# A transformer forward pass with several attention forms and feed-forward layers

A Trainium2 kernel in Tile, and a series of changes to it. Each change is traced through the code, then its result is given.

The kernel traces 256 tokens as two tiles of 128 through feed-forward blocks, a recurrent layer, latent attention and layers that mix `nsa` and `moba` attention. Most steps load weights by DMA into `raw`. `nc.scalar.copy` and a subtraction split them into high and low parts, and `mm3` adds three matmuls per product into a PSUM bank. Attention is cut into jobs placed by `at` on a counter of matmul columns; `poll`, called from `mm3`, traces jobs as they fall due, and `until` pulls them forward. Tile supplies all semaphores, so the written order matters through the pools: tiles of one tag take slots in the order of their first writes.

## The inputs

The reference program's inputs, by name, type and shape:

~~~text
x: float32 [1, 256, 1024]
p: float32 [2, 1, 256, 256]
positions: int32 [1, 256]
norm_gains: float32 [2, 4, 1024]
ffn_w_in: float32 [2, 2, 1024, 5632]
ffn_w_out: float32 [2, 2, 2816, 1024]
ple_w_gate: float32 [2, 1024, 1024]
ple_w_in: float32 [2, 256, 1024]
a_w_in: float32 [1, 1024, 4096]
a_lb_logits: float32 [2, 1024]
a_out_gain: float32 [1, 128]
a_w_out: float32 [1, 1024, 1024]
kv_norm_in: float32 [1024]
kv_w_down: float32 [1024, 320]
kv_latent_norm: float32 [256]
kv_w_up: float32 [256, 4096]
b_w_dq: float32 [1, 1024, 512]
b_q_norm: float32 [1, 512]
b_w_uq: float32 [1, 512, 3072]
b_w_out: float32 [1, 2048, 1024]
final_norm: float32 [1024]
c_2: float32 [1, 1024]
w_ada_2: float32 [2, 1024, 3072]
b_ada_2: float32 [2, 3072]
g_pre_2: float32 [2, 1024]
g_post_2: float32 [2, 1024]
w_in_2: float32 [2, 1024, 3864]
w_out_2: float32 [2, 1024, 1024]
pe_k_2: float32 [2, 32, 64]
pe_v_2: float32 [2, 32, 64]
w_ck1_2: float32 [2, 2048, 64]
w_ck2_2: float32 [2, 64, 64]
w_cv1_2: float32 [2, 2048, 64]
w_cv2_2: float32 [2, 64, 64]
~~~

## The kernel

This version passes the check below. Parts that the changes do not touch are left out, as marked.

~~~python
import math
from contextlib import ExitStack, contextmanager
import numpy as np
import concourse.bass as bass
import concourse.tile as tile
from concourse import bass_isa
from concourse import mybir
from concourse._compat import with_exitstack
F32 = mybir.dt.float32
F32R = mybir.dt.float32r
BF = mybir.dt.bfloat16
I32 = mybir.dt.int32
AF = mybir.ActivationFunctionType
OP = mybir.AluOpType
AX = mybir.AxisListType
D = 1024
FF = 2816
EPS = 1e-6
BIG = 2.0 ** 100
NEGM = -1e30
LAG = 1
AHEAD = 2
HPT = 60
READY, SOFT, TURNED, WINS, SPACE = 9600, 16000, 4000, 20000, 19000
AHEAD_OF = 150
INV_FREQ = [
    1065353216, 1061157137, 1058010522, 1054337179, 1050798235, 1047712803, 1043732615, 1040747895,
    1036831949, 1033475085, 1030116802, 1026341397, 1023510243, 1019364175, 1016180025, 1012562930,
    1008981770, 1005959600, 1001931932, 998911607, 995049016, 991652109, 988353832, 984533390,
    981668463, 977573004, 974350870, 970790693, 967166816, 964208661, 960132947, 957076594]
C_DIST, C_DISTC, C_OKC, C_INVF, C_SGN, C_ID, C_MASK, C_COLS = (
# ... lines 32 to 55 left out
class Step:
    __slots__ = ("load", "tok", "joint", "first", "grp")
    def __init__(self, load, tok, joint, first, grp):
        self.load, self.tok, self.joint, self.first, self.grp = load, tok, joint, first, grp
class Builder:
    def __init__(self, ctx, tc, a, stop=None):
        self.tc, self.nc, self.a, self.stop = tc, tc.nc, a, stop
        pool = lambda n, b, **k: ctx.enter_context(tc.tile_pool(name=n, bufs=b, **k))
        self.const = pool("const", 1)
        self.rawp = pool("raw", 3)
        self.whip = pool("whi", 7)
        self.wlop = pool("wlo", 7)
        self.t4p = pool("t4", 15)
        self.t2p = pool("t2", 5)
        self.h32p = pool("h32", 2)
        self.junkp = pool("junk", 1)
        self.t1p = pool("t1", 3)
        self.pp = pool("P", 4)
        self.ptp = pool("PT", 2)
        self.biasp = pool("bias", 2)
        self.smallp = pool("small", 12)
        self.miscp = pool("misc", 1)
        self.modp = pool("mod", 2)
        self.accp, self.attp = [pool(n, 4, space=bass.MemoryType.PSUM) for n in ("acc", "att")]
        self.steps, self.grp, self.ngrp, self.dq = [], None, 0, []
        self.clock, self.jobs, self.njobs, self.inside = 0, [], 0, False
        self.ss, self.r, self.src = {}, {}, {}
        self.setup()
    def t4(self, dt=F32, name="t4"):
        return self.t4p.tile([128, 1024], dt, name=name, tag="t4")
    def t4v(self, k, dt=F32, name="t4"):
        return self.t4(dt, name).rearrange("p (k n) -> p k n", k=k)
    def t4hl(self, name):
        return [self.t4v(4, F32R, name) for _ in range(2)]
    def t2(self, dt=F32, name="t2"):
        return self.t2p.tile([128, 512], dt, name=name, tag="t2")
    def t1(self, dt=F32, name="t1"):
        return self.t1p.tile([128, 256], dt, name=name, tag="t1")
    def prob(self):
        return self.pp.tile([128, 416], F32, name="P", tag="P")
    def small(self, n, name="sm"):
        return self.smallp.tile([128, 16], F32, name=name, tag="sm")[:, :n]
    def acc(self):
        return self.accp.tile([128, 512], F32, name="acc", tag="acc")
    def att(self):
        return self.attp.tile([128, 512], F32, name="att", tag="att")
    def tr(self):
        return self.attp.tile([128, 512], F32, name="tr", tag="att")
    def unit(self, parts, nk, n, order=None, spare=False, pool=False):
        nc = self.nc
        raw = self.rawp.tile([128, 2048], F32, name="raw", tag="raw")[:, :nk * n].rearrange("p (k n) -> p k n", k=nk)
        for view, ap in parts:
            nc.sync.dma_start(out=view(raw), in_=ap)
        if self.then:
            self.then()
            self.then = None
        per = max(1, 1024 // n)
        out = []
        for k in range(0, nk, per):
            m = min(per, nk - k)
            hl = [p.tile([128, 1024], F32R, name=g, tag=g)[:, :m * n].rearrange("p (k n) -> p k n", k=m)
                  for p, g in (((self.t4p, "t4"),) * 2 if spare else ((self.whip, "whi"), (self.wlop, "wlo")))]
            for src, dst in order or [(lambda r: r,) * 2]:
                x = src(raw[:, k:k + m])
                nc.scalar.copy(out=dst(hl[0]), in_=x)
                (nc.gpsimd if pool else nc.vector).tensor_tensor(out=dst(hl[1]), in0=x, in1=dst(hl[0]), op=OP.subtract)
            out += [[x[:, i] for x in hl] for i in range(m)]
        return out
    def kunit(self, w, k0, nk, c0, n, **how):
        ap = w[k0 * 128:(k0 + nk) * 128, c0:c0 + n].rearrange("(k p) n -> p k n", p=128)
        return self.unit([(lambda r: r, ap)], nk, n, **how)
    @staticmethod
    def cols(w, s):
        return [x[:, s] for x in w]
    def mm3(self, out, l, r, first, last):
        self.poll()
        self.clock += 3 * (r[0].free_size() + 32)
        for i, (x, y) in enumerate(((0, 0), (0, 1), (1, 0))):
            self.nc.tensor.matmul(out, lhsT=l[x], rhs=r[y], start=first and i == 0, stop=last and i == 2)
    def mm(self, out, l, r, start=True, stop=True):
        self.clock += 4 * r.free_size() * max(l.shape[0], 64) * max(l.free_size(), 64) // 128 ** 2
        self.nc.tensor.matmul(out, lhsT=l, rhs=r, start=start, stop=stop)
    def add(self, load=None, tok=None, joint=None, first=None):
        self.steps.append(Step(load, tok, joint, first, self.grp))
    @contextmanager
    def group(self, on=True):
        self.ngrp += 1
        keep, self.grp = self.grp, self.ngrp if on else self.grp
        yield
        self.grp = keep
    def later(self, fn, age=1):
        self.dq.append([age, fn])
    def at(self, cols, fn):
        self.njobs += 1
        self.jobs.append((self.clock + cols, self.njobs, fn))
    def run_job(self):
        job = min(self.jobs, key=lambda j: j[:2])
        self.jobs.remove(job)
        keep, self.inside = self.inside, True
        job[2]()
        self.inside = keep
    def poll(self):
        while not self.inside and self.jobs and min(j[0] for j in self.jobs) <= self.clock:
            self.run_job()
    def until(self, done):
        while not done():
            self.run_job()
    def event(self):
        due = [d for d in self.dq if d[0] <= 0]
        self.dq = [[d[0] - 1, d[1]] for d in self.dq if d[0] > 0]
        for _, fn in due:
            fn()
    def weave(self, main, extra):
        keep, self.steps = self.steps, []
# ... lines 170 to 175 left out
        for i, m in enumerate(ms):
            self.steps.append(m)
            while k < len(es) and (k + 1) * n <= (i + 1) * len(es) + n // 2:
                self.steps.append(es[k])
                k += 1
    def flush(self):
        st, W, wait = self.steps, {}, []
        n = len(st)
        def load(j):
            if j < n:
                W[j] = st[j].load() if st[j].load else None
        begun = set()
        def begin(j, t):
            if st[j].first and (j, t) not in begun:
                begun.add((j, t))
                st[j].first(t)
# ... lines 192 to 203 left out
        for i in range(n):
# ... lines 205 to 209 left out
            load(i + AHEAD)
            wait.append(i)
            last = g is not None and (i + 1 == n or st[i + 1].grp != g)
            while wait and (last or len(wait) > LAG) and (last or g is None or st[wait[0]].grp != g):
                if last and len(wait) == 1 and i + 1 < n:
                    begin(i + 1, 0)
                second()
        while wait:
            second()
        while self.dq:
# ... lines 220 to 222 left out
    def setup(self):
        nc, a, const = self.nc, self.a, self.const
        self.idt = const.tile([128, 128], F32, name="idt")
        nc.scalar.dma_start(out=self.idt, in_=a["consts"][:, C_ID:C_ID + 128])
        self.X = [const.tile([128, D], F32, name=f"X{t}") for t in range(2)]
        self.half = const.tile([128, 16], F32, name="half")
        nc.vector.memset(self.half, -0.5)
        self.gc, self.go = {}, {}
        self.columns("norm", (("norm_gains", "l j (k p) -> (l j k) p"),))
        self.hT = [const.tile([128, 8, 256], F32R, name=f"hT{s}") for s in range(2)]
        self.load_x(0)
        self.then = lambda: self.load_x(1)
# ... lines 235 to 238 left out
    def setup_rest(self):
        nc, a = self.nc, self.a
        self.C = self.const.tile([128, C_ID], F32, name="C")
# ... lines 242 to 247 left out
    def columns(self, name, rows):
# ... lines 249 to 257 left out
        self.gc[name] = self.const.tile([128, o], F32, name=name)
# ... lines 259 to 262 left out
    def stat(self, t, g, ss):
        junk = self.junkp.tile([128, 512], BF, name="junk", tag="junk")
        self.nc.scalar.activation(out=junk, in_=self.X[t][:, g * 512:(g + 1) * 512], func=AF.Square, scale=D ** -0.5,
                                  accum_out=ss[:, g:g + 1])
    def after(self, t, g, nxt):
# ... lines 268 to 300 left out
        if nxt == "final":
            self.later(lambda: nc.gpsimd.tensor_scalar(out=X, in0=X, scalar1=r, scalar2=1.0, op0=OP.mult, op1=OP.mult))
    def rsqrt(self, ss, w=1):
        nc = self.nc
        ms, r = self.small(w, "ms"), self.small(w, "rstd")
        if isinstance(ss, tuple):
            nc.vector.tensor_scalar(out=ms, in0=ss[0], scalar1=ss[1], scalar2=EPS, op0=OP.add, op1=OP.add)
        else:
            nc.vector.tensor_scalar(out=ms, in0=ss, scalar1=EPS, scalar2=None, op0=OP.add)
        nc.gpsimd.tensor_tensor(out=r, in0=ms, in1=self.half[:, :w], op=OP.pow)
        return r
    def rstd(self, src, n):
        junk, ss = self.junkp.tile([128, 512], BF, name="junk", tag="junk"), self.small(1, "ss")
        self.nc.scalar.activation(out=junk[:, :n], in_=src, func=AF.Square, scale=n ** -0.5, accum_out=ss)
        return self.rsqrt(ss)
    def put_T(self, t, src, nk, outs, shift=None):
        nc = self.nc
        for g in range(0, nk, 4):
# ... lines 319 to 322 left out
            for gains, dst in outs:
                h = self.h32p.tile([128, 512], F32, name="h32", tag="h32").rearrange("p (k n) -> p k n", k=4)[:, :m]
# ... lines 325 to 332 left out
    def hT_dst(self, g):
        return [x[:, g:g + 4] for x in self.hT]
    def split(self, src, dst):
        self.nc.scalar.copy(out=dst[0], in_=src)
        self.nc.vector.tensor_tensor(out=dst[1], in0=src, in1=dst[0], op=OP.subtract)
# ... lines 338 to 341 left out
    def tsl(self, v, k, t):
        return [x[:, k, t * 128:(t + 1) * 128] for x in v]
    def ffn(self, l, j, nxt, r=None):
# ... lines 345 to 347 left out
        S = {} if r is None else r
        def aT(k, t):
            return self.tsl(S["aT", k // 4], k % 4, t)
        def first(t):
            S["r", t] = self.norm(t, gains)
# ... lines 353 to 359 left out
        for c in range(6):
            n = 512 if c < 5 else 256
            nk = 1024 // n
            for k0 in range(0, 8, nk):
                def load(c=c, k0=k0, n=n, nk=nk):
                    parts = []
                    for g in range(2):
# ... lines 367 to 370 left out
                def tok(t, w, c=c, k0=k0, n=n, nk=nk):
                    if k0 == 0:
                        ps = [self.acc() for _ in range(2 * n // 512)]
                        S["ps", t] = ps, [ps[0][:, :n], ps[-1][:, -n:]]
                    banks, gu = S["ps", t]
                    for k in range(nk):
                        for g, ps in enumerate(banks):
                            self.mm3(ps, self.tsl(self.hT, k0 + k, t), self.cols(w[k], slice(g * 512, (g + 1) * 512)),
                                     k0 + k == 0, k0 + k == 7)
                    if k0 + nk == 8:
                        s, u = self.t2(name="sil"), self.t2(name="au")
                        with self.tc.high_priority(offset=60):
                            nc.scalar.activation(out=s[:, :n], in_=gu[0], func=AF.Silu, scale=S["r", t])
                            nc.vector.scalar_tensor_tensor(out=u[:, :n], in0=gu[1], scalar=S["r", t],
                                                           in1=s[:, :n], op0=OP.mult, op1=OP.mult)
                        self.later(lambda: put(t, c, u, n // 128))
# ... lines 387 to 389 left out
    def residual(self, f, nxt="plain"):
        def fin(t, ps):
            X = self.X[t]
# ... lines 393 to 401 left out
    def out_proj(self, nk, load, aT, fin, last=2):
        S = {}
        for kp in range(nk // 2):
            def tok(t, w, kp=kp):
                if kp == 0:
                    S[t] = [self.acc() for _ in range(2)]
                end = kp == nk // 2 - 1
                for g, k in ((0, 0), (0, 1), (1, 0), (1, 1)) if end else ((0, 0), (1, 0), (0, 1), (1, 1)):
                    self.mm3(S[t][g], aT(kp * 2 + k, t), self.cols(w[k], slice(g * 512, (g + 1) * 512)),
                                 kp == 0 and k == 0, end and k == 1)
                if end:
                    with self.tc.high_priority(offset=60):
                        fin(t, S[t])
            if kp == nk // 2 - last:
                self.ngrp += 1
            keep, self.grp = self.grp, self.ngrp if kp >= nk // 2 - last else self.grp
            self.add(lambda kp=kp: load(kp), tok)
            self.grp = keep
    def act_gemm(self, w, c0, n, fin, first=None, K=8, h=None, **how):
        S = {}
        h = h or (lambda k, t: self.tsl(self.hT, k, t))
        per = min(K, 2048 // n)
        k0 = 0
        while k0 < K:
            nk = min(per, K - k0)
            def tok(t, wt, k0=k0, nk=nk):
                if k0 == 0:
                    S[t] = self.acc()
                for k in range(nk):
                    self.mm3(S[t][:, :n], h(k0 + k, t), wt[k],
                             k0 + k == 0, k0 + k == K - 1)
                if k0 + nk == K:
                    with self.tc.high_priority(offset=60):
                        fin(t, S[t])
            self.add(lambda k0=k0, nk=nk: self.kunit(w, k0, nk, c0, n, **how), tok,
                     first=first if k0 == 0 else None)
            k0 += nk
    def ple(self, l, nxt):
        nc, a = self.nc, self.a
        S = {}
# ... lines 442 to 456 left out
        def tok_in(t, w):
            S["in", t] = self.t4(name="pin")
            ps = [self.acc() for _ in range(2)]
            for g in range(2):
# ... lines 461 to 463 left out
                nc.scalar.copy(out=S["in", t][:, s], in_=ps[g])
        def fin(g):
            def f(t, ps):
                s = slice(g * 512, (g + 1) * 512)
# ... lines 468 to 473 left out
        def first(t):
            S["r", t] = self.norm(t, gains)
# ... lines 476 to 479 left out
    def lower_bounds(self):
        nc = self.nc
        lb = self.lb = self.const.tile([128, 24], F32, name="lb")
# ... lines 483 to 493 left out
    def hgrn(self):
        nc, a = self.nc, self.a
        w = a["a_w_in"][0]
        S = {"v": {}, "sg": {}, "fqk": {}, "og": {}}
# ... lines 498 to 508 left out
        def fin_g(hg):
# ... lines 510 to 513 left out
            return f
        def feat(hg, h2, kind):
            def joint(wt):
                if kind == "f" and h2 == 0:
                    S["fqk"][hg] = [self.t4v(4, name=n) for n in ("F", "q", "k")]
                fqk = S["fqk"][hg]
                ps = self.acc()
                for i in range(2):
                    for k in range(8):
                        self.mm3(ps[:, i * 256:(i + 1) * 256], self.cols(wt[k], slice(i * 128, (i + 1) * 128)),
                                 [x[:, k] for x in self.hT], k == 0, k == 7)
                psv = ps.rearrange("p (h n) -> p h n", h=2)
                hs = slice(2 * h2, 2 * h2 + 2)
                if kind == "q":
                    nc.scalar.activation(out=fqk[1][:, hs], in_=psv, func=AF.Copy, scale=128.0 ** -0.5)
                    return
                nc.scalar.activation(out=fqk[0][:, hs], in_=psv, func=AF.Sigmoid)
                nc.scalar.activation(out=fqk[2][:, hs], in_=psv, func=AF.Sigmoid, scale=-1.0)
                lb = self.lb
                for i in range(2):
                    h = hg * 4 + 2 * h2 + i
                    nc.vector.tensor_scalar(out=fqk[0][:, 2 * h2 + i], in0=fqk[0][:, 2 * h2 + i],
                                            scalar1=lb[:, 8 + h:9 + h], scalar2=lb[:, h:h + 1],
                                            op0=OP.mult, op1=OP.add)
                    nc.vector.tensor_scalar(out=fqk[2][:, 2 * h2 + i], in0=fqk[2][:, 2 * h2 + i],
                                            scalar1=lb[:, 8 + h:9 + h], scalar2=None, op0=OP.mult)
            return joint
        def chain(hg):
            fqk = S["fqk"][hg]
            F, A, B = (x.rearrange("p h n -> p (h n)") for x in fqk)
# ... lines 544 to 547 left out
            def scores(t):
# ... lines 549 to 554 left out
                return ps
            def keep(t, ps, lev, wide=False):
                for b, r in enumerate(halves):
                    c = slice(0, 128) if wide and b == 0 else r
# ... lines 559 to 565 left out
            T = F
            coarse = {}
            for lev, m in enumerate((1, 2, 4, 8, 16, 32, 64)):
# ... lines 569 to 593 left out
                if m < 64:
                    T2 = self.t2(name="T")[:, :nb]
                    nc.vector.tensor_tensor(out=T2, in0=Tv[:, :, 0], in1=Tv[:, :, 1], op=OP.mult)
                    T = T2
# ... lines 598 to 645 left out
    def rope_tables(self):
# ... lines 647 to 656 left out
        for name, turn in (("cosT", 0.25), ("sinT", 0.0)):
            n, r = self.t2(name="turns")[:, :256], const.tile([128, 256], F32, name=name)
# ... lines 659 to 671 left out
        self.cosT, self.sinT = tabs
    def rope(self, ps, scale, dst):
        nc = self.nc
        q, w = self.t1(name="rope0"), self.t1(name="rope1")
# ... lines 676 to 681 left out
    def shared_kv(self):
        nc, a, const = self.nc, self.a, self.const
        S = {}
        kvT = {}
        self.ckvT = [const.tile([128, 2, 256], F32R, name=f"ckvT{s}") for s in range(2)]
        self.krT = const.tile([128, 256], F32, name="krT")
# ... lines 688 to 691 left out
        def first(t):
            S["r", t] = self.norm(t, self.gcol("norm_gains", 32, 8), more=[(self.gcol("kv_norm_in", 0, 8), dst)])
        def fin(t, ps):
            c = self.t2(name="ckv")
            nc.scalar.activation(out=c[:, :320], in_=ps[:, :320], func=AF.Copy, scale=S["r", t])
# ... lines 697 to 708 left out
        with self.group():
            self.act_gemm(a["kv_w_down"], 0, 320, fin, first=first, h=lambda k, t: self.tsl(kvT[k // 4 * 4], k % 4, t))
        return S
    def exps(self, ps, bias, P, rs, more=0):
        nc = self.nc
        mx = self.small(2, "mx")
        for t, s in enumerate((slice(0, 128), slice(128, 384))):
            o = s.start + (t + 1) * more
            nc.vector.tensor_tensor_reduce(out=P[:, s], in0=ps[:, o:o + s.stop - s.start], in1=bias[:, s], scale=-1.0,
                                           scalar=3e38, op0=OP.add, op1=OP.min, accum_out=mx[:, t:t + 1])
            nc.scalar.activation(out=P[:, s], in_=P[:, s], func=AF.Exp, scale=-1.0, bias=mx[:, t:t + 1],
                                 accum_out=rs[:, t:t + 1])
    def scaled(self, P, r):
        for t, s in enumerate((slice(0, 128), slice(128, 384))):
            self.nc.vector.tensor_scalar(out=P[:, s], in0=P[:, s], scalar1=r[:, t:t + 1], scalar2=None, op0=OP.mult)
    def softmax(self, ps, bias):
        P, rs, ri = self.prob()[:, :384], self.small(2, "rs"), self.small(2, "ri")
        self.exps(ps, bias, P, rs)
        self.nc.vector.reciprocal(out=ri, in_=rs)
        self.scaled(P, ri)
        return P
    def pT_of(self, P):
        nc = self.nc
        self.clock += 3 * 256
        pt = self.tr()[:, :384]
        for k in range(3):
            nc.tensor.transpose(pt[:, k * 128:(k + 1) * 128], P[:, k * 128:(k + 1) * 128], self.idt)
        PT = self.ptp.tile([128, 384], F32, name="PT", tag="PT")
        nc.scalar.copy(out=PT, in_=pt)
        return PT
    def mla(self):
        nc, a = self.nc, self.a
        S = {}
# ... lines 742 to 747 left out
        def first(t):
            S["r", t] = self.norm(t, gains)
# ... lines 750 to 756 left out
        def kv_up(g):
            def tok(t, w):
                if t == 0:
                    S["V", g] = self.t4(name="V").rearrange("p (t n) -> p t n", t=2)
                ps = self.acc()
                for k in range(2):
                    self.mm3(ps.rearrange("p (h n) -> p h n", h=4), self.tsl(self.ckvT, k, t),
                             [x.rearrange("p (h c n) -> p h c n", h=4, c=2)[:, :, 1] for x in w[k]], k == 0, k == 1)
                nc.vector.tensor_copy(out=S["V", g][:, t], in_=ps)
            def joint(w):
                KT = S["K", g] = self.t4(name="KT").rearrange("p (h n) -> p h n", h=4)
                for h2 in range(2):
                    ps = self.acc()
                    for i in range(2):
                        for k in range(2):
                            c = (2 * h2 + i) * 256
                            self.mm3(ps[:, i * 256:(i + 1) * 256], self.cols(w[k], slice(c, c + 128)),
                                     [x[:, k] for x in self.ckvT], k == 0, k == 1)
                    nc.vector.tensor_copy(out=KT[:, 2 * h2:2 * h2 + 2], in_=ps.rearrange("p (h n) -> p h n", h=2))
            return tok, joint
        def load_q(c0):
            src = lambda r: r.rearrange("p k (h n) -> p k h n", h=2)
            order = [(lambda r: src(r)[:, :, :, 0:128], lambda r: src(r[:, :, 0:256])),
                     (lambda r: src(r)[:, :, :, 128:192], lambda r: src(r[:, :, 256:384]))]
            ap = a["b_w_uq"][0][:, c0:c0 + 384].rearrange("(k p) n -> p k n", p=128)
            return self.unit([(lambda r: r, ap)], 4, 384, order)
        def q_up(g, h2):
            def joint(w):
                qT = self.t2(name="qT").rearrange("p (h n) -> p h n", h=2)
                ps = self.acc()
                for i in range(2):
                    for k in range(4):
                        self.mm3(ps[:, i * 256:(i + 1) * 256], self.cols(w[k], slice(i * 128, i * 128 + 128)),
                                 [x[:, k] for x in cqT], k == 0, k == 3)
                nc.scalar.activation(out=qT, in_=ps.rearrange("p (h n) -> p h n", h=2), func=AF.Copy, scale=scale)
                pr = self.acc()[:, :256]
                for k in range(4):
                    self.mm3(pr, self.cols(w[k], slice(256, 384)), [x[:, k] for x in cqT], k == 0, k == 3)
                qr = self.t1(name="qr")
                self.rope(pr, scale, qr)
                self.at(READY, lambda: attend(g, h2, qT, qr))
            return joint
        def attend(g, h2, qT, qr):
            KT, V = S["K", g], S["V", g]
# ... lines 801 to 808 left out
            with self.tc.high_priority(offset=AHEAD_OF):
                P = [self.softmax(p, S["mask"]) for p in ps]
            PT = []
            def turn():
                PT.extend(self.pT_of(p) for p in P)
                self.at(TURNED, out)
            def out():
                po = self.att().rearrange("p (h n) -> p h n", h=2)
                for i in range(2):
                    vs = slice((2 * h2 + i) * 128, (2 * h2 + i + 1) * 128)
                    self.mm(po[:, i], V[:, 0, vs], PT[i][:, 0:256], True, False)
                    self.mm(po[:, i, 128:], V[:, 1, vs], PT[i][:, 256:384], False, True)
                if h2 == 0:
                    S["o", g] = self.t4hl("oT")
                self.split(po, [x[:, 2 * h2:2 * h2 + 2] for x in S["o", g]])
                S["done", g * 2 + h2] = True
# ... lines 825 to 842 left out
    def ada_start(self):
        self.cs = self.const.tile([128, 8], F32, name="cs")
        self.nc.scalar.activation(out=self.cs, in_=self.gcol("c_2", 0, 8), func=AF.Silu)
        self.mod = {}
    def ada(self, l):
        nc, a = self.nc, self.a
        S = {}
        w = a["w_ada_2"][l]
        def load(c, kp):
# ... lines 852 to 857 left out
            raw = self.rawp.tile([128, 2048], F32, name="raw", tag="raw")
# ... lines 859 to 861 left out
        def joint(c, kp):
            def f(raw):
                s = S["acc"][c]
                for k in range(2):
                    nc.vector.scalar_tensor_tensor(out=s, in0=raw[:, k * 1024:(k + 1) * 1024],
                                                   scalar=self.cs[:, kp * 2 + k:kp * 2 + k + 1], in1=s,
                                                   op0=OP.mult, op1=OP.add)
            return f
        def total(c):
            tot = self.t4(name="tot")
            nc.gpsimd.partition_all_reduce(tot, S["acc"][c], 128, bass_isa.ReduceOp.add)
            if c == 2:
                GP = self.t4(name="GP")
# ... lines 875 to 878 left out
            col = S["col", c] = self.modp.tile([128, 8], F32, name=f"col{c}", tag=f"col{c}")
# ... lines 880 to 890 left out
    def bias(self, slope):
        b = self.biasp.tile([128, 416], F32, name="bias", tag="bias")[:, :414]
        self.nc.gpsimd.tensor_scalar(out=b, in0=self.C[:, C_DIST:C_DIST + 414], scalar1=-(2.0 ** -(slope + 1)),
                                     scalar2=1.0, op0=OP.mult, op1=OP.mult)
        return b
# ... lines 896 to 899 left out
    def layer2(self, l):
        nc, a = self.nc, self.a
        w, w_out = a["w_in_2"][l], a["w_out_2"][l]
        S = {}
# ... lines 904 to 907 left out
        def fin_vm(t, ps):
            if t == 0:
                S["vm"] = self.t4(name="vm").rearrange("p (t n) -> p t n", t=2)
            nc.vector.tensor_copy(out=S["vm"][:, t], in_=ps)
        self.ngrp += 1
        self.grp = self.ngrp
        self.act_gemm(w, 1024, 512, fin_vm, first=first)
        for k0, nk in ((0, 3), (3, 3), (6, 2)):
            def tok(t, wt, k0=k0, nk=nk):
                if k0 == 0:
                    S["vv", t] = self.acc()
                for k in range(nk):
                    self.mm3(S["vv", t][:, :304].rearrange("p (b n) -> p b n", b=2), self.tsl(self.hT, k0 + k, t),
                             [bass.AP(tensor=x.tensor, offset=x[:, 128:].offset, ap=[list(x.ap[0]), [256, 2], [1, 152]])
                              for x in wt[k]], k0 + k == 0, k0 + k == 7)
                if k0 == 6:
                    vv = S["v", t] = self.t2(name="vsw")
                    nc.vector.tensor_copy(out=vv[:, :304], in_=S["vv", t][:, :304])
                    gt = S["gt", t] = self.miscp.tile([128, 24], F32, name="gates", tag=f"gates{t}")
                    nc.scalar.activation(out=gt, in_=S["vv", t][:, 280:304], func=AF.Sigmoid)
            def joint(wt, k0=k0, nk=nk):
                if k0 == 0:
                    S["kk"] = [self.att() for _ in range(2)]
                for k in range(nk):
                    for i in range(2):
                        self.mm3(S["kk"][i][:, :256], self.cols(wt[k], slice(i * 256, i * 256 + 128)),
                                 [x[:, k0 + k] for x in self.hT], k0 + k == 0, k0 + k == 7)
                if k0 == 6:
                    keys = self.t4(name="keys")
                    S["keys"] = keys[:, :271], keys[:, 512:768]
                    for i in range(2):
                        nc.scalar.copy(out=S["keys"][i][:, -256:], in_=S["kk"][i][:, :256])
            self.add(lambda k0=k0, nk=nk: self.kunit(w, k0, nk, 2816, 536), tok, joint)
            if k0 == 0:
                self.grp = None
        def two(wt):
            ps = self.acc()
            for i in range(2):
                for k in range(8):
                    self.mm3(ps[:, i * 256:(i + 1) * 256], self.cols(wt[k], slice(i * 128, (i + 1) * 128)),
                             [x[:, k] for x in self.hT], k == 0, k == 7)
            return ps.rearrange("p (h n) -> p h n", h=2)
        def pair_unit(c0):
            parts, order = [], []
            for g in range(2):
                parts.append((lambda r, g=g: r[:, :, g * 128:(g + 1) * 128],
                              w[:, c0 + g * 256:c0 + g * 256 + 128].rearrange("(k p) n -> p k n", p=128)))
                order.append((lambda r, g=g: r[:, :, g * 128:(g + 1) * 128].rearrange("p k (i n) -> p k i n", i=2),
                              lambda r, g=g: r.rearrange("p k (i g n) -> p k i g n", g=2, i=2)[:, :, :, g]))
            return self.unit(parts, 8, 256, order)
        def load_cmp():
            S["w1"] = []
            w2 = S["w2"] = self.miscp.tile([128, 128], F32, name="w2", tag="w2")
            for b, (n1, n2) in enumerate((("w_ck1_2", "w_ck2_2"), ("w_cv1_2", "w_cv2_2"))):
                w1 = self.t4(name="w1").rearrange("p (j n) -> p j n", j=16)
                nc.scalar.dma_start(out=w1, in_=a[n1][l].rearrange("(j p) n -> p j n", p=128))
                S["w1"].append(w1)
                for i in range(2):
                    nc.scalar.dma_start(out=w2[b * 64:(b + 1) * 64, i * 64:(i + 1) * 64], in_=a[n2][l])
            return self.kunit(w, 0, 8, 2560, 256)
        def cmp(wt):
            ps = two(wt)
            wins = []
            for b, pe in enumerate(("pe_k_2", "pe_v_2")):
                KD = self.t4(name="KD")[:, :514].rearrange("p (g n) -> p g n", g=2)
                for g in range(2):
                    src = ps[g * 64:(g + 1) * 64, b]
                    nc.scalar.copy(out=KD[0:64, g, 1:257], in_=src)
                    nc.scalar.copy(out=KD[64:128, g, 0:256], in_=src)
                kv = KD[:, :, 1:257].rearrange("p g (i j two) -> p g i j two", i=16, two=2)[:, :, :, :, 0]
                W = self.t2(name="win").rearrange("p (a j g i) -> p a j g i", a=2, j=8, g=2)
                for h in range(2):
                    for g in range(2):
                        nc.vector.tensor_tensor(
                            out=W[:, h, :, g].rearrange("p j i -> p i j"), in0=kv[:, g],
                            in1=self.gcol(pe, l * 16 + 8 * h, 8)[:, None, :].to_broadcast([128, 16, 8]), op=OP.add)
                wins.append(W)
            self.at(WINS, lambda: hidden(wins))
        rows = [slice(b * 64, (b + 1) * 64) for b in range(2)]
        def hidden(wins):
# ... lines 988 to 993 left out
            u, z = [self.miscp.tile([128, 30], F32, name=n, tag=n) for n in ("gu", "gz")]
# ... lines 995 to 997 left out
            nc.vector.tensor_tensor(out=z, in0=z, in1=u, op=OP.mult)
            nc.scalar.activation(out=z, in_=z, func=AF.Tanh, scale=math.sqrt(2.0 / math.pi))
            nc.vector.tensor_scalar(out=z, in0=z, scalar1=1.0, scalar2=0.5, op0=OP.add, op1=OP.mult)
            nc.vector.tensor_tensor(out=z, in0=z, in1=u, op=OP.mult)
            self.at(TURNED, lambda: keys_of(z))
        def keys_of(z):
            pc = self.tr()
            w2 = S["w2"]
            self.mm(pc[:, :30], w2[0:64], z[0:64])
            for g, r in enumerate(rows):
                nc.vector.tensor_copy(out=S["keys"][0][r, :15], in_=pc[r, g * 15:(g + 1) * 15])
            pv = self.tr()
            for g in range(2):
                self.mm(pv[:15, g * 64:(g + 1) * 64], z[64:128, g * 15:(g + 1) * 15], w2[64:128, 0:64])
            vc = self.miscp.tile([16, 128], F32, name="vcmp", tag="vcmp")
            nc.vector.tensor_copy(out=vc[:15], in_=pv[:15, :128])
            S["cmp"] = vc
        self.add(load_cmp, None, cmp)
        def feat(name, h2, fn):
            def joint(wt):
                ps = two(wt)
                if h2 == 0:
                    fm[name] = self.t4v(4, name=name)
                fn(fm[name][:, 2 * h2:2 * h2 + 2], ps)
            return joint
        def ev_q(o, ps):
            nc.scalar.activation(out=o, in_=ps, func=AF.Copy, scale=0.125)
        def ev_k(o, ps):
            nc.vector.tensor_copy(out=o, in_=ps)
        def ev_z(o, ps):
            nc.scalar.activation(out=o, in_=ps, func=AF.Silu)
        def put_y(k, po, z):
            if k % 4 == 0:
                S["y", k // 4] = self.t4hl("yT")
            y = self.t1(name="y32")
            nc.vector.tensor_tensor(out=y, in0=po, in1=z, op=OP.mult)
            self.split(y, [x[:, k % 4] for x in S["y", k // 4]])
            S["done", k] = True
        def moba(i):
            self.until(lambda: ("turned", 7 if i < 2 else i - 2) in S)
            q, k = fm["qm"], fm["km"]
            PT = []
            ps = [self.att()[:, :384] for _ in rows]
            self.scores(ps, [q[r, i] for r in rows], [k[r, i] for r in rows])
            with self.tc.high_priority(offset=AHEAD_OF):
                P = [self.softmax(ps[h], self.bias(2 * i + h)) for h in range(2)]
            vs = [slice((2 * i + h) * 64, (2 * i + h + 1) * 64) for h in range(2)]
            def turn():
                PT.extend(self.pT_of(p) for p in P)
                S["turned", i] = True
                self.at(TURNED, out)
            def out():
                po = self.att()[:, :256]
                for h, r in enumerate(rows):
                    self.mm(po[r], S["vm"][:, 0, vs[h]], PT[h][:, 0:256], True, False)
                for h, r in enumerate(rows):
                    self.mm(po[r, 128:], S["vm"][:, 1, vs[h]], PT[h][:, 256:384], False, True)
                put_y(i, po, fm["zm"][:, i])
            self.at(SOFT, turn)
        def nsa(i):
            self.until(lambda: "cmp" in S and (i == 0 or ("turned", 3 + i) in S))
            q = fm["qn"]
            vc = S["cmp"]
            bias = [self.bias(4 * g + i) for g in range(2)]
            rs, ri = [[self.small(6, n) for _ in rows] for n in ("rs6", "ri6")]
            Ps = [[self.prob() for _ in range(2)] for _ in rows]
            Pcs = [P[0][:, 384:414].rearrange("p (t n) -> p t n", t=2) for P in Ps]
            for b in range(2):
                ps = [self.att() for _ in rows]
                more = 15 * (b == 0)
                self.scores(ps, [q[r, i] for r in rows], [S["keys"][b][r] for r in rows], more)
                with self.tc.high_priority(offset=AHEAD_OF):
                    if b == 0:
# ... lines 1071 to 1081 left out
            with self.tc.high_priority(offset=AHEAD_OF):
                for g in range(2):
                    nc.vector.reciprocal(out=ri[g], in_=rs[g])
                    nc.vector.tensor_tensor(out=ri[g][:, 4:6], in0=ri[g][:, 4:6], in1=self.C[:, C_OKC:C_OKC + 2],
                                            op=OP.mult)
# ... lines 1087 to 1091 left out
                    for b in range(2):
                        self.scaled(Ps[g][b], ri[g][:, 2 * b:2 * b + 2])
                    nc.vector.tensor_tensor(out=Pcs[g], in0=Pcs[g], in1=ri[g][:, 4:6, None].to_broadcast([128, 2, 15]),
                                            op=OP.mult)
            O = {}
            def turn(b):
                O[b] = [self.pT_of(Ps[g][b]) for g in range(2)]
                if b == 0:
                    pt = self.tr()[:15].rearrange("p (g n) -> p g n", g=2)
                    for g in range(2):
                        for t in range(2):
                            nc.tensor.transpose(pt[:, g, t * 128:(t + 1) * 128], Pcs[g][:, t], self.idt)
                    O["c"] = self.t2(name="PTc").rearrange("p (g n) -> p g n", g=2)[:15]
                    nc.scalar.copy(out=O["c"], in_=pt)
                self.at(TURNED, lambda: out(b))
            def out(b):
                if b == 0:
                    O["po"] = self.att()[:, :256]
                po, PT = O["po"], O[b]
                vs = [slice(b * 152 + g * 64, b * 152 + (g + 1) * 64) for g in range(2)]
                for g, r in enumerate(rows):
                    self.mm(po[r], S["v", 0][:, vs[g]], PT[g][:, 0:256], b == 0, False)
                for g, r in enumerate(rows):
                    self.mm(po[r, 128:], S["v", 1][:, vs[g]], PT[g][:, 256:384], False, False)
                if b == 0:
                    turn(1)
                    S["turned", 4 + i] = True
                    return
                for g, r in enumerate(rows):
                    self.mm(po[r], vc[:15, r], O["c"][:, g], False, True)
                put_y(4 + i, po, fm["zn"][:, i])
            self.at(2 * SOFT, lambda: turn(0))
        for h2 in range(2):
            for nm, c0, ev in (("qn", 2048, ev_q), ("zn", 3352, ev_z)):
                self.add(lambda c=c0 + h2 * 128: pair_unit(c), None, feat(nm, h2, ev))
            self.add(None, None, lambda _, h2=h2: [self.at(READY + i * SPACE, lambda i=i: nsa(2 * h2 + i)) for i in range(2)])
        for h2 in range(2):
            for nm, c0, ev in (("qm", 0, ev_q), ("km", 512, ev_k), ("zm", 1536, ev_z)):
                self.add(lambda c=c0 + h2 * 256: self.kunit(w, 0, 8, c, 256), None, feat(nm, h2, ev))
            self.add(None, None, lambda _, h2=h2: [self.at(READY + i * SPACE // 2, lambda i=i: moba(2 * h2 + i))
                                                   for i in range(2)])
        def load_out(kp):
            if kp < 2:
                parts = []
                for g in range(2):
                    o = 512 + g * 256 + kp * 128
                    parts.append((lambda r, g=g: r[g * 64:(g + 1) * 64], w_out[o:o + 128].rearrange("(k p) n -> p k n", p=64)))
                return self.unit(parts, 2, D)
            return self.kunit(w_out, kp * 2 - 4, 2, 0, D, spare=True)
        def fin(t, ps):
            ss, z = self.small(2, "ssy"), []
            for g in range(2):
                junk = self.junkp.tile([128, 512], BF, name="junk", tag="junk")
                nc.scalar.activation(out=junk, in_=ps[g], func=AF.Square, scale=D ** -0.5, accum_out=ss[:, g:g + 1])
                z.append(self.t2(name="z"))
                nc.vector.tensor_tensor(out=z[g], in0=ps[g], in1=self.mod[l][2][:, g * 512:(g + 1) * 512], op=OP.mult)
            r = self.rsqrt((ss[:, 0:1], ss[:, 1:2]))
            for g in range(2):
                X = self.X[t][:, g * 512:(g + 1) * 512]
                nc.vector.scalar_tensor_tensor(out=X, in0=z[g], scalar=r, in1=X, op0=OP.mult, op1=OP.add)
                self.after(t, g, "out" if l else "pre")
        def yT(k, t):
            self.until(lambda: ("done", (k + 4) % 8) in S)
            return self.tsl(S["y", 1 - k // 4], k % 4, t)
        self.out_proj(8, load_out, yT, fin, 4)
@with_exitstack
def kernel_body(ctx, tc, a, out, stop=None):
    b = Builder(ctx, tc, a, stop)
    b.out = out
    nc = tc.nc
    def done(name):
        if stop != name:
            return False
        b.flush()
        for t in range(2 if stop != "b1" else 0):
            nc.sync.dma_start(out=out[0, t * 128:(t + 1) * 128], in_=b.X[t])
        return True
    late = lambda f: (lambda: b.add(None, None, lambda _: f()))
    b.weave(lambda: b.ffn(0, 0, "pre"), lambda: [late(f)() for f in (b.setup_rest, b.lower_bounds)])
    if done("ffn00"):
        return
    b.hgrn()
# ... lines 1174 to 1198 left out
_INS = ['x', 'p', 'positions', 'norm_gains', 'ffn_w_in', 'ffn_w_out', 'ple_w_gate', 'ple_w_in', 'a_w_in',
# ... lines 1200 to 1202 left out
def kernel(**inputs):
# ... lines 1204 to 1210 left out
    for name, v in arrays.items():
        a[name[3:-5]] = nc.dram_tensor(name, v.shape, mybir.dt.from_np(v.dtype), kind="ExternalInput").ap()
    out = nc.dram_tensor("out_0_dram", (1, 256, D), F32, kind="ExternalOutput").ap()
# ... lines 1214 to 1218 left out
~~~

## The check

Each version is built for the chip and then run in the instruction-level simulator with its race detector on. The run must end, and the outputs must be finite and agree with the reference within bounds. A version can fail by a data race (a PSUM bank conflict among them), a semaphore race, a deadlock, NaN or inf, wrong values, a read of memory that it has not written, or a refusal by the build. The simulator fills memory that was never written with NaN and refuses most reads of bytes that still belong to an earlier tile. Tile gives a tile its slot at its first write; tiles of one tag take their slots in the order in which the code first writes them, while other ready work may be reordered; a deadlock over slots is found when the kernel is built.

## Change 1, to the kernel above

~~~diff
--- before.py
+++ after.py
@@ -76,7 +76,7 @@
         self.smallp = pool("small", 12)
         self.miscp = pool("misc", 1)
         self.modp = pool("mod", 2)
-        self.accp, self.attp = [pool(n, 4, space=bass.MemoryType.PSUM) for n in ("acc", "att")]
+        self.bankp = pool("bank", 8, space=bass.MemoryType.PSUM)
         self.steps, self.grp, self.ngrp, self.dq = [], None, 0, []
         self.clock, self.jobs, self.njobs, self.inside = 0, [], 0, False
         self.ss, self.r, self.src = {}, {}, {}
@@ -95,12 +95,14 @@
         return self.pp.tile([128, 416], F32, name="P", tag="P")
     def small(self, n, name="sm"):
         return self.smallp.tile([128, 16], F32, name=name, tag="sm")[:, :n]
+    def bank(self, name):
+        return self.bankp.tile([128, 512], F32, name=name, tag="bank")
     def acc(self):
-        return self.accp.tile([128, 512], F32, name="acc", tag="acc")
+        return self.bank("acc")
     def att(self):
-        return self.attp.tile([128, 512], F32, name="att", tag="att")
+        return self.bank("att")
     def tr(self):
-        return self.attp.tile([128, 512], F32, name="tr", tag="att")
+        return self.bank("tr")
     def unit(self, parts, nk, n, order=None, spare=False, pool=False):
         nc = self.nc
         raw = self.rawp.tile([128, 2048], F32, name="raw", tag="raw")[:, :nk * n].rearrange("p (k n) -> p k n", k=nk)
@@ -1034,7 +1036,6 @@
             self.split(y, [x[:, k % 4] for x in S["y", k // 4]])
             S["done", k] = True
         def moba(i):
-            self.until(lambda: ("turned", 7 if i < 2 else i - 2) in S)
             q, k = fm["qm"], fm["km"]
             PT = []
             ps = [self.att()[:, :384] for _ in rows]
~~~

The change replaces the separate "acc" and "att" PSUM pools of four with one eight-slot pool under the tag "bank", and removes the wait on "turned" at the start of moba. Two things are to be checked: whether "bank" tiles, first written in code order, always get a slot while open accumulators hold theirs, and whether moba's P tiles get slots while earlier P tiles await their transposes.

In the printed code the accumulators that stay open from step to step number at most four: two per token tile in `out_proj` and `ffn`, or two `S["vv", t]` with two `S["kk"]`. `O["po"]` adds one. Scores and `tr` banks are filled and read inside one job. A feature unit's accumulator with a slot needs no other bank for its remaining matmuls and its reader, so these can be placed ahead of a waiting tile. Five held of eight leave three.

`nsa` still waits for "turned", so its P tiles follow the previous transposes. A feature unit is 16 `mm3` of 864 columns, 13,824. From the step that schedules `nsa(3)`, counting the units' columns alone, that call is due at 28,600 and its `turn(0)` 32,000 later, while `moba(0)` is due at 51,072 and `moba(1)` at 60,572. Jobs' columns delay the mobas further, so at worst both wait for P with two score banks each. The other four banks serve one feature accumulator, `O["po"]` and two `tr`, so `nsa(3)` transposes and frees four P slots for the mobas' four tiles. `moba(2)` falls due at least 41,472 columns after `moba(0)`, whose own `turn` comes after 16,000.

Verdict: it passes the check.

Result: the version passed the check.

## Change 2, to the kernel above

~~~diff
--- before.py
+++ after.py
@@ -21,7 +21,7 @@
 LAG = 1
 AHEAD = 2
 HPT = 60
-READY, SOFT, TURNED, WINS, SPACE = 9600, 16000, 4000, 20000, 19000
+READY, SOFT, TURNED, WINS, NSA, MOBA = 9600, 16000, 4000, 20000, 26000, 14000
 AHEAD_OF = 150
 INV_FREQ = [
     1065353216, 1061157137, 1058010522, 1054337179, 1050798235, 1047712803, 1043732615, 1040747895,
@@ -78,7 +78,7 @@
         self.modp = pool("mod", 2)
         self.accp, self.attp = [pool(n, 4, space=bass.MemoryType.PSUM) for n in ("acc", "att")]
         self.steps, self.grp, self.ngrp, self.dq = [], None, 0, []
-        self.clock, self.jobs, self.njobs, self.inside = 0, [], 0, False
+        self.clock, self.pace, self.jobs, self.njobs, self.inside, self.held = 0, 0, [], 0, False, []
         self.ss, self.r, self.src = {}, {}, {}
         self.setup()
     def t4(self, dt=F32, name="t4"):
@@ -148,6 +148,10 @@
     def at(self, cols, fn):
         self.njobs += 1
         self.jobs.append((self.clock + cols, self.njobs, fn))
+    def paced(self, cols, space, fn):
+        t = max(cols, self.pace - self.clock)
+        self.at(t, fn)
+        self.pace = self.clock + t + space
     def run_job(self):
         job = min(self.jobs, key=lambda j: j[:2])
         self.jobs.remove(job)
@@ -155,6 +159,11 @@
         job[2]()
         self.inside = keep
     def poll(self):
+        if not self.inside:
+            due = [f for c, f in self.held if c()]
+            self.held = [h for h in self.held if not h[0]()]
+            for f in due:
+                self.at(0, f)
         while not self.inside and self.jobs and min(j[0] for j in self.jobs) <= self.clock:
             self.run_job()
     def until(self, done):
@@ -912,6 +921,8 @@
         self.ngrp += 1
         self.grp = self.ngrp
         self.act_gemm(w, 1024, 512, fin_vm, first=first)
+        self.grp = None
+        self.add(lambda: load_cmp(), None, lambda wt: cmp(wt))
         for k0, nk in ((0, 3), (3, 3), (6, 2)):
             def tok(t, wt, k0=k0, nk=nk):
                 if k0 == 0:
@@ -933,13 +944,9 @@
                         self.mm3(S["kk"][i][:, :256], self.cols(wt[k], slice(i * 256, i * 256 + 128)),
                                  [x[:, k0 + k] for x in self.hT], k0 + k == 0, k0 + k == 7)
                 if k0 == 6:
-                    keys = self.t4(name="keys")
-                    S["keys"] = keys[:, :271], keys[:, 512:768]
                     for i in range(2):
                         nc.scalar.copy(out=S["keys"][i][:, -256:], in_=S["kk"][i][:, :256])
             self.add(lambda k0=k0, nk=nk: self.kunit(w, k0, nk, 2816, 536), tok, joint)
-            if k0 == 0:
-                self.grp = None
         def two(wt):
             ps = self.acc()
             for i in range(2):
@@ -964,6 +971,8 @@
                 S["w1"].append(w1)
                 for i in range(2):
                     nc.scalar.dma_start(out=w2[b * 64:(b + 1) * 64, i * 64:(i + 1) * 64], in_=a[n2][l])
+            keys = self.t4(name="keys")
+            S["keys"] = keys[:, :271], keys[:, 512:768]
             return self.kunit(w, 0, 8, 2560, 256)
         def cmp(wt):
             ps = two(wt)
@@ -1012,13 +1021,13 @@
             vc = self.miscp.tile([16, 128], F32, name="vcmp", tag="vcmp")
             nc.vector.tensor_copy(out=vc[:15], in_=pv[:15, :128])
             S["cmp"] = vc
-        self.add(load_cmp, None, cmp)
         def feat(name, h2, fn):
             def joint(wt):
                 ps = two(wt)
                 if h2 == 0:
                     fm[name] = self.t4v(4, name=name)
                 fn(fm[name][:, 2 * h2:2 * h2 + 2], ps)
+                S[name, h2] = True
             return joint
         def ev_q(o, ps):
             nc.scalar.activation(out=o, in_=ps, func=AF.Copy, scale=0.125)
@@ -1047,6 +1056,9 @@
                 S["turned", i] = True
                 self.at(TURNED, out)
             def out():
+                if ("zm", i // 2) not in S:
+                    self.held.append((lambda: ("zm", i // 2) in S, out))
+                    return
                 po = self.att()[:, :256]
                 for h, r in enumerate(rows):
                     self.mm(po[r], S["vm"][:, 0, vs[h]], PT[h][:, 0:256], True, False)
@@ -1105,6 +1117,9 @@
                     nc.scalar.copy(out=O["c"], in_=pt)
                 self.at(TURNED, lambda: out(b))
             def out(b):
+                if b and ("zn", i // 2) not in S:
+                    self.held.append((lambda: ("zn", i // 2) in S, lambda: out(b)))
+                    return
                 if b == 0:
                     O["po"] = self.att()[:, :256]
                 po, PT = O["po"], O[b]
@@ -1121,15 +1136,29 @@
                     self.mm(po[r], vc[:15, r], O["c"][:, g], False, True)
                 put_y(4 + i, po, fm["zn"][:, i])
             self.at(2 * SOFT, lambda: turn(0))
-        for h2 in range(2):
-            for nm, c0, ev in (("qn", 2048, ev_q), ("zn", 3352, ev_z)):
-                self.add(lambda c=c0 + h2 * 128: pair_unit(c), None, feat(nm, h2, ev))
-            self.add(None, None, lambda _, h2=h2: [self.at(READY + i * SPACE, lambda i=i: nsa(2 * h2 + i)) for i in range(2)])
-        for h2 in range(2):
-            for nm, c0, ev in (("qm", 0, ev_q), ("km", 512, ev_k), ("zm", 1536, ev_z)):
-                self.add(lambda c=c0 + h2 * 256: self.kunit(w, 0, 8, c, 256), None, feat(nm, h2, ev))
-            self.add(None, None, lambda _, h2=h2: [self.at(READY + i * SPACE // 2, lambda i=i: moba(2 * h2 + i))
-                                                   for i in range(2)])
+        def unit(nm, h2):
+            c0, ev = dict(qn=(2048, ev_q), zn=(3352, ev_z), qm=(0, ev_q), km=(512, ev_k), zm=(1536, ev_z))[nm]
+            if nm[1] == "n":
+                load = lambda: pair_unit(c0 + h2 * 128)
+            else:
+                load = lambda: self.kunit(w, 0, 8, c0 + h2 * 256, 256)
+            self.add(load, None, feat(nm, h2, ev))
+        def attentions(fn, h2, space):
+            self.add(None, None, lambda _: [self.paced(READY, space, lambda i=i: fn(2 * h2 + i)) for i in range(2)])
+        unit("qn", 0)
+        attentions(nsa, 0, NSA)
+        unit("qn", 1)
+        attentions(nsa, 1, NSA)
+        unit("zn", 0)
+        unit("qm", 0)
+        unit("km", 0)
+        attentions(moba, 0, MOBA)
+        unit("zn", 1)
+        unit("zm", 0)
+        unit("qm", 1)
+        unit("km", 1)
+        attentions(moba, 1, MOBA)
+        unit("zm", 1)
         def load_out(kp):
             if kp < 2:
                 parts = []
@@ -1153,7 +1182,7 @@
         def yT(k, t):
             self.until(lambda: ("done", (k + 4) % 8) in S)
             return self.tsl(S["y", 1 - k // 4], k % 4, t)
-        self.out_proj(8, load_out, yT, fin, 4)
+        self.out_proj(8, load_out, yT, fin, 3)
 @with_exitstack
 def kernel_body(ctx, tc, a, out, stop=None):
     b = Builder(ctx, tc, a, stop)
~~~

The change moves the compression step and keys allocation earlier, reorders the feature units, paces nsa and moba, holds out until its gate exists, and passes 3 to out_proj. Two things are to be checked: whether PT and att tiles of a held out leave slots for later turns, and whether until always has a job to run while its condition depends on entries in held.

`moba`'s `out` tests ("zm", i // 2) before `self.att()`, so while held it keeps two PT tiles and no att bank. `nsa`'s `out` is held only for b = 1, with two PT tiles and `O["po"]`. `ptp` has two slots, so a later turn's two copies wait and keep two `tr` banks. With the moba's `po` that is three of four att slots. With `O["po"]` it is also three, and that second pass writes no new att tile. The awaited halves come from units that use the `acc` pool. `unit("zm", 0)` precedes `attentions(moba, 1, MOBA)`, so only one moba turn can stand behind a held `out`.

"turned" is set in `moba`'s `turn` and in `nsa`'s `out(0)`, and neither is ever held, so those waits need only queued jobs. `yT` waits for "done". Heads 4 to 7 need "zn", whose units are followed by more `mm3`, each polling outside a job. Heads 0 to 3 are asked for at kp 2 and 3, after kp 0's `mm3` has polled with every "zm" half present. Held entries are then queued, and no `out` is held again.

Verdict: it passes the check.

Result: the version passed the check.

## Change 3, on top of change 2

This one passes the check and is taken as given; a later change starts from it.

~~~diff
--- before.py
+++ after.py
@@ -168,6 +168,8 @@
             self.run_job()
     def until(self, done):
         while not done():
+            if not self.jobs:
+                self.poll()
             self.run_job()
     def event(self):
         due = [d for d in self.dq if d[0] <= 0]
@@ -1034,16 +1036,24 @@
         def ev_k(o, ps):
             nc.vector.tensor_copy(out=o, in_=ps)
         def ev_z(o, ps):
-            nc.scalar.activation(out=o, in_=ps, func=AF.Silu)
+            nc.scalar.activation(out=o, in_=ps, func=AF.Exp, scale=-1.0)
+            nc.vector.tensor_scalar(out=o, in0=o, scalar1=1.0, scalar2=None, op0=OP.add)
+            nc.vector.reciprocal(out=o, in_=o)
+            nc.vector.tensor_tensor(out=o, in0=ps, in1=o, op=OP.mult)
         def put_y(k, po, z):
-            if k % 4 == 0:
+            if ("y", k // 4) not in S:
                 S["y", k // 4] = self.t4hl("yT")
             y = self.t1(name="y32")
             nc.vector.tensor_tensor(out=y, in0=po, in1=z, op=OP.mult)
             self.split(y, [x[:, k % 4] for x in S["y", k // 4]])
             S["done", k] = True
+        def z_of(k):
+            prev = {4: None, 0: 7}.get(k, k - 1)
+            return (("zn", "zm")[k < 4], k % 4 // 2) in S and (prev is None or ("done", prev) in S)
+        def free(k):
+            need = {4: "cmp", 0: ("done", 7), 1: ("done", 7)}.get(k, ("done", k - 1 if k > 4 else k - 2))
+            return need in S
         def moba(i):
-            self.until(lambda: ("turned", 7 if i < 2 else i - 2) in S)
             q, k = fm["qm"], fm["km"]
             PT = []
             ps = [self.att()[:, :384] for _ in rows]
~~~

## Change 4, on top of change 2

~~~diff
--- before.py
+++ after.py
@@ -168,6 +168,8 @@
             self.run_job()
     def until(self, done):
         while not done():
+            if not self.jobs:
+                self.poll()
             self.run_job()
     def event(self):
         due = [d for d in self.dq if d[0] <= 0]
@@ -944,6 +946,8 @@
                         self.mm3(S["kk"][i][:, :256], self.cols(wt[k], slice(i * 256, i * 256 + 128)),
                                  [x[:, k0 + k] for x in self.hT], k0 + k == 0, k0 + k == 7)
                 if k0 == 6:
+                    keys = self.t4(name="keys")
+                    S["keys"] = keys[:, :271], keys[:, 512:768]
                     for i in range(2):
                         nc.scalar.copy(out=S["keys"][i][:, -256:], in_=S["kk"][i][:, :256])
             self.add(lambda k0=k0, nk=nk: self.kunit(w, k0, nk, 2816, 536), tok, joint)
~~~

The change makes until poll when jobs is empty, and allocates a second keys tile, rebinding S["keys"], in the joint at k0 == 6 while load_cmp's allocation stays. Two things are to be checked: whether until can always obtain a job while its condition is unmet, and whether the keys tile nsa's scores read has both its first 15 columns and its last 256 written.

"turned" is set in `moba`'s `turn` and in `nsa`'s `out(0)`, neither of which is ever held, so waits inside a job rest on queued jobs. Outside a job, `poll` now moves ready `held` entries when `jobs` is empty. The first place holds.

`load_cmp` binds `S["keys"]` to one tile. `cmp` queues `hidden` 20,000 columns later, and `hidden` queues `keys_of` 4,000 after that. `keys_of` alone writes columns 0 to 14, into whatever `S["keys"]` names then. The three steps after `cmp` charge 16 `mm3` of 3 * (304 + 32) = 1,008 and 16 of 864, 29,952 in all, or 26,928 if the first step's tok for one tile precedes `cmp`'s joint. With a poll at every `mm3`, `hidden` is at most 1,008 late, so `keys_of` is due by 25,008 plus `hidden`'s own columns, which move both sides.

Only after those matmuls does the joint at `k0 == 6` rebind `S["keys"]`. Its copies fill `[:, -256:]`, columns 15 to 270. `nsa(0)` passes `S["keys"][0]` with `more` = 15, so its scores read 15 columns of `keys` that nothing wrote and that still belong to an earlier t4 tile.

Verdict: it reads memory that it has not written, or goes out of bounds.

Result: the version read memory that it had not written, or went out of bounds.

~~~text
RuntimeError: Attempt to read data for sbuf tensor keys_10102 (id: 1591) accessed memory that's potentially conflicting with
  - t4_9501 (line 116, id: 1496)
~~~

## Change 5, on top of change 1

~~~diff
--- before.py
+++ after.py
@@ -1036,6 +1036,7 @@
             self.split(y, [x[:, k % 4] for x in S["y", k // 4]])
             S["done", k] = True
         def moba(i):
+            self.until(lambda: ("turned", 7 if i < 2 else i - 2) in S)
             q, k = fm["qm"], fm["km"]
             PT = []
             ps = [self.att()[:, :384] for _ in rows]
~~~

The change puts back, at the start of moba, the until on the "turned" key of an earlier nsa or moba, with the shared "bank" pool kept. Two things are to be checked: whether the jobs that set each awaited "turned" key are queued when until runs inside a job, and whether jobs run there first write their "bank" tiles in an order eight slots can serve.

`moba(0)` and `moba(1)` wait for ("turned", 7), which `nsa(3)` sets in `out(0)`. `nsa(3)` is due 28,600 columns after its scheduling step; `moba(0)` is due at least 3 * 13,824 + 9,600 = 51,072 after it. So `nsa(3)` has been traced, and its `turn(0)` is queued or past and queues `out(0)`. Should `until` meet `moba(1)` first, that call waits for the same key and needs nothing from the suspended one. `moba(2)` and `moba(3)` wait for keys 0 and 1. They are due at least 41,472 columns after their partners, whose `turn` is queued 16,000 after each. `nsa`'s own waits are those of the version it starts from.

Jobs run inside `until` write three `tr` banks for `turn(0)`, then `O["po"]`, then two `tr` for `turn(1)`. Each `tr` is read by a copy in the same job. The interrupted feature unit holds one `acc` bank, so the peak is five of eight. The moba's two score banks come after these transposes, so its P tiles find slots already released in code order, and `exps` reads the banks at once.

Verdict: it passes the check.

Result: the version passed the check.

## Change 6, on top of change 5

~~~diff
--- before.py
+++ after.py
@@ -1057,7 +1057,7 @@
                 put_y(i, po, fm["zm"][:, i])
             self.at(SOFT, turn)
         def nsa(i):
-            self.until(lambda: "cmp" in S and (i == 0 or ("turned", 3 + i) in S))
+            self.until(lambda: "cmp" in S)
             q = fm["qn"]
             vc = S["cmp"]
             bias = [self.bias(4 * g + i) for g in range(2)]
~~~

The change shortens nsa's opening until to wait only for "cmp", no longer for the previous nsa's "turned" key. Two things are to be checked: whether an nsa's four P tiles can get the pool's four slots when the previous nsa's transposes come later in the code, and whether the "bank" tiles its scores write leave slots for those transposes and for O["po"].

The scheduling step puts `nsa(0)` at 9,600 columns and `nsa(1)` at 28,600. `nsa(0)` queues `turn(0)` another 2 * SOFT = 32,000 later, from 41,600. Two units of 13,824 then bring the next scheduling step, so `nsa(2)` is due at 37,248. Scores shift this little: `nsa(0)`'s columns count on both sides, and `nsa(1)`'s four 512-column banks cost at most 4,096 at `mm`'s two per column, giving 41,344. So `nsa(1)` and `nsa(2)` are both traced before `nsa(0)`'s transposes. `nsa(0)` holds all four P slots, and `nsa(1)`'s first P tile must wait for `turn(0)`.

Each call writes four score banks, two per b, which stay held until the softmax moves them into P. `nsa(1)` keeps four. Its two bias tiles stay held as well, so `nsa(2)`'s bias waits and its four banks stay too. Feature accumulators finish and hand their slots on, so all eight "bank" slots end with scores. `turn(0)` then needs a `tr` bank. That bank waits for a score bank, the score bank for a P slot, and the P slot for the transposes that write this `tr`. The circle is closed.

Verdict: it deadlocks.

Result: the version deadlocked.

~~~text
DeadlockException: Deadlock detected!
Tile bias_10552 (needed by I-10553, InstTensorScalarPtr from kernel.py::895) is waiting for a slot of tag 'bias' (without tag= or offset=, a tile's tag is its name) of pool 'bias' (bufs=2); all of that tag's slots are held by bias_10422, bias_10424.
Tile P_10430 (needed by I-10441, InstCustomDveAnt from kernel.py::1076) is waiting for a slot of tag 'P' (without tag= or offset=, a tile's tag is its name) of pool 'P' (bufs=4); all of that tag's slots are held by P_10288, P_10289, P_10290, P_10291.
Tile whi_10869 (needed by I-10871, InstTensorCopy from kernel.py::122) is waiting for a slot of tag 'whi' (without tag= or offset=, a tile's tag is its name) of pool 'whi' (bufs=7); all of that tag's slots are held by whi_10371, whi_10375, whi_10507, whi_10511, whi_10663, whi_10667, whi_10865.
[cut]
~~~

## Change 7, on top of change 1

~~~diff
--- before.py
+++ after.py
@@ -1045,7 +1045,6 @@
             vs = [slice((2 * i + h) * 64, (2 * i + h + 1) * 64) for h in range(2)]
             def turn():
                 PT.extend(self.pT_of(p) for p in P)
-                S["turned", i] = True
                 self.at(TURNED, out)
             def out():
                 po = self.att()[:, :256]
@@ -1056,7 +1055,7 @@
                 put_y(i, po, fm["zm"][:, i])
             self.at(SOFT, turn)
         def nsa(i):
-            self.until(lambda: "cmp" in S and (i == 0 or ("turned", 3 + i) in S))
+            self.until(lambda: "cmp" in S)
             q = fm["qn"]
             vc = S["cmp"]
             bias = [self.bias(4 * g + i) for g in range(2)]
@@ -1116,7 +1115,6 @@
                     self.mm(po[r, 128:], S["v", 1][:, vs[g]], PT[g][:, 256:384], False, False)
                 if b == 0:
                     turn(1)
-                    S["turned", 4 + i] = True
                     return
                 for g, r in enumerate(rows):
                     self.mm(po[r], vc[:15, r], O["c"][:, g], False, True)
~~~

The change removes the "turned" keys set in moba and nsa, and leaves nsa waiting only for "cmp". Two things are to be checked: whether no remaining until depends on a "turned" key, and whether successive nsa calls can get P and "bank" slots in code order when an earlier call's turn, which reads its P tiles, is traced later.

The version it starts from has no `until` in `moba`. After the edit `nsa` waits for "cmp", and the other `until` printed in `layer2`, in `yT`, waits for ("done", ...), which `put_y` sets. No wait printed there names "turned", so the removed assignments strand nobody.

What is lost is the order between `nsa` calls. `prob()` is called four times per `nsa` and the pool has four slots, released only by the transposes in `turn(0)` and `turn(1)`. Counted from the first scheduling step, `nsa(1)` is due at READY + SPACE = 28,600 columns, and `nsa(2)` at 27,648 + 9,600 = 37,248 plus at most 4,096 for `nsa(1)`'s four score banks. `nsa(0)`'s `turn(0)` is due from 41,600, and `nsa(0)`'s own columns delay both alike.

So `nsa(1)` writes four `att` banks whose softmax has no P slot, and its two bias tiles stay held. `nsa(2)` lacks bias slots and leaves four more banks full. That is eight of eight in "bank". The next tile, the `tr` of `turn(0)`, finds none. Without it `nsa(0)`'s P tiles are never read out, `nsa(1)` gets no P slot, and no score bank is freed: a deadlock over slots.

Verdict: it deadlocks.

Result: the version deadlocked.

~~~text
DeadlockException: Deadlock detected!
Tile bias_10552 (needed by I-10553, InstTensorScalarPtr from kernel.py::895) is waiting for a slot of tag 'bias' (without tag= or offset=, a tile's tag is its name) of pool 'bias' (bufs=2); all of that tag's slots are held by bias_10422, bias_10424.
Tile P_10430 (needed by I-10441, InstCustomDveAnt from kernel.py::1074) is waiting for a slot of tag 'P' (without tag= or offset=, a tile's tag is its name) of pool 'P' (bufs=4); all of that tag's slots are held by P_10288, P_10289, P_10290, P_10291.
Tile whi_10869 (needed by I-10871, InstTensorCopy from kernel.py::122) is waiting for a slot of tag 'whi' (without tag= or offset=, a tile's tag is its name) of pool 'whi' (bufs=7); all of that tag's slots are held by whi_10371, whi_10375, whi_10507, whi_10511, whi_10663, whi_10667, whi_10865.
[cut]
~~~

## Change 8, on top of change 3

~~~diff
--- before.py
+++ after.py
@@ -21,7 +21,7 @@
 LAG = 1
 AHEAD = 2
 HPT = 60
-READY, SOFT, TURNED, WINS, NSA, MOBA = 9600, 16000, 4000, 20000, 26000, 14000
+READY, SOFT, TURNED, WINS, NSA, MOBA = 9600, 16000, 4000, 20000, 22000, 11000
 AHEAD_OF = 150
 INV_FREQ = [
     1065353216, 1061157137, 1058010522, 1054337179, 1050798235, 1047712803, 1043732615, 1040747895,
@@ -152,25 +152,33 @@
         t = max(cols, self.pace - self.clock)
         self.at(t, fn)
         self.pace = self.clock + t + space
+    def when(self, cond, fn):
+        if cond():
+            fn()
+        else:
+            self.held.append((cond, fn))
     def run_job(self):
         job = min(self.jobs, key=lambda j: j[:2])
         self.jobs.remove(job)
         keep, self.inside = self.inside, True
         job[2]()
         self.inside = keep
+    def wake(self):
+        due = [h for h in self.held if h[0]()]
+        self.held = [h for h in self.held if h not in due]
+        for _, fn in due:
+            self.at(0, fn)
     def poll(self):
-        if not self.inside:
-            due = [f for c, f in self.held if c()]
-            self.held = [h for h in self.held if not h[0]()]
-            for f in due:
-                self.at(0, f)
-        while not self.inside and self.jobs and min(j[0] for j in self.jobs) <= self.clock:
+        if self.inside:
+            return
+        self.wake()
+        while self.jobs and min(j[0] for j in self.jobs) <= self.clock:
             self.run_job()
+            self.wake()
     def until(self, done):
         while not done():
-            if not self.jobs:
-                self.poll()
             self.run_job()
+            self.wake()
     def event(self):
         due = [d for d in self.dq if d[0] <= 0]
         self.dq = [[d[0] - 1, d[1]] for d in self.dq if d[0] > 0]
@@ -731,7 +739,8 @@
                                  accum_out=rs[:, t:t + 1])
     def scaled(self, P, r):
         for t, s in enumerate((slice(0, 128), slice(128, 384))):
-            self.nc.vector.tensor_scalar(out=P[:, s], in0=P[:, s], scalar1=r[:, t:t + 1], scalar2=None, op0=OP.mult)
+            self.nc.gpsimd.tensor_scalar(out=P[:, s], in0=P[:, s], scalar1=r[:, t:t + 1], scalar2=1.0, op0=OP.mult,
+                                         op1=OP.mult)
     def softmax(self, ps, bias):
         P, rs, ri = self.prob()[:, :384], self.small(2, "rs"), self.small(2, "ri")
         self.exps(ps, bias, P, rs)
@@ -1077,7 +1086,6 @@
                 put_y(i, po, fm["zm"][:, i])
             self.at(SOFT, turn)
         def nsa(i):
-            self.until(lambda: "cmp" in S and (i == 0 or ("turned", 3 + i) in S))
             q = fm["qn"]
             vc = S["cmp"]
             bias = [self.bias(4 * g + i) for g in range(2)]
@@ -1117,6 +1125,9 @@
                                             op=OP.mult)
             O = {}
             def turn(b):
+                if not z_of(4 + i):
+                    self.held.append((lambda: z_of(4 + i), lambda: turn(b)))
+                    return
                 O[b] = [self.pT_of(Ps[g][b]) for g in range(2)]
                 if b == 0:
                     pt = self.tr()[:15].rearrange("p (g n) -> p g n", g=2)
@@ -1154,7 +1165,9 @@
                 load = lambda: self.kunit(w, 0, 8, c0 + h2 * 256, 256)
             self.add(load, None, feat(nm, h2, ev))
         def attentions(fn, h2, space):
-            self.add(None, None, lambda _: [self.paced(READY, space, lambda i=i: fn(2 * h2 + i)) for i in range(2)])
+            def begin(i):
+                return lambda: self.when(lambda: free(i + 4 * (fn is nsa)), lambda: fn(i))
+            self.add(None, None, lambda _: [self.paced(READY, space, begin(2 * h2 + i)) for i in range(2)])
         unit("qn", 0)
         attentions(nsa, 0, NSA)
         unit("qn", 1)
@@ -1164,10 +1177,10 @@
         unit("km", 0)
         attentions(moba, 0, MOBA)
         unit("zn", 1)
-        unit("zm", 0)
         unit("qm", 1)
         unit("km", 1)
         attentions(moba, 1, MOBA)
+        unit("zm", 0)
         unit("zm", 1)
         def load_out(kp):
             if kp < 2:
@@ -1182,9 +1195,10 @@
             for g in range(2):
                 junk = self.junkp.tile([128, 512], BF, name="junk", tag="junk")
                 nc.scalar.activation(out=junk, in_=ps[g], func=AF.Square, scale=D ** -0.5, accum_out=ss[:, g:g + 1])
+                if g:
+                    r = self.rsqrt((ss[:, 0:1], ss[:, 1:2]))
                 z.append(self.t2(name="z"))
                 nc.vector.tensor_tensor(out=z[g], in0=ps[g], in1=self.mod[l][2][:, g * 512:(g + 1) * 512], op=OP.mult)
-            r = self.rsqrt((ss[:, 0:1], ss[:, 1:2]))
             for g in range(2):
                 X = self.X[t][:, g * 512:(g + 1) * 512]
                 nc.vector.scalar_tensor_tensor(out=X, in0=z[g], scalar=r, in1=X, op0=OP.mult, op1=OP.add)
~~~

The change starts attentions through when and free, holds nsa's turn on z_of, adds wake, tightens pacing, moves scaled to gpsimd, issues rsqrt earlier and places "zm" 0 later. Two things are to be checked: whether moba's PT tiles fit two slots while an earlier out waits for "zm", and whether until has a job whenever run_job is called with its condition unmet.

`free` lets each `nsa` start only after the previous one's "done", and `moba(0)` and `moba(1)` only after ("done", 7). One `nsa` spends 32,000 + 4,000 + 4,000 columns between its jobs, so by the clock `nsa(3)` finishes after 9,600 + 160,000 columns of matmul steps. The nine units left, "zm" 0 and 1 last, take 9 * 13,824 = 124,416, and `yT` first asks for head 7 at kp 1, after them. So both "zm" halves are in `S` when a moba starts, and its `out` finds them. If `moba(1)`'s `turn` precedes `moba(0)`'s `out`, its PT copies wait with two `tr` banks held. `moba(0)`'s `po` is the third of four att slots, and its matmuls release both PT slots. `moba(2)` needs ("done", 0).

`nsa` and `moba` no longer call `until`; `yT` does. Kp 0 asks for heads 4 and 5, done by 89,600. Its `mm3` polls, and `wake` queues whatever the feature units made ready. From then on held conditions rest only on "done" keys. These are set inside jobs, and `wake` follows every `run_job`. The earliest unfinished attention therefore always has its next job in `jobs`.

Verdict: it passes the check.

Result: the version passed the check.
